# A change to a kernel

A Trainium2 kernel in Tile for eight cores. Each change is traced through the code before it is run; then its result is given, and at the end why.

## The inputs

From the reference program:

~~~python
D_MODEL = 1024
BATCH = 1
SEQ = 1024
DEPTH = 1
CHUNK = 64
N_META = 16
Q_BLOCK = 128
C_CONV = D_MODEL // 2
CONV_K = 31
N_HEADS = D_MODEL // 128
QK_NOPE = 64
QK_ROPE = 32
V_DIM = 64
Q_LORA = 3 * D_MODEL // 8
KV_LORA = D_MODEL // 4
ROPE_THETA = 10000.0
D_ATTN = N_HEADS * V_DIM
D_MIX = C_CONV + D_ATTN
N_IN = 2 * C_CONV + Q_LORA + KV_LORA + QK_ROPE
N_GROUPS = 4
EXPERTS_PER_GROUP = 8
N_EXPERTS = N_GROUPS * EXPERTS_PER_GROUP
TOP_K = 2
D_EXPERT = D_MODEL // 4
MOE_BLOCK = 128
DEEPNORM_ALPHA = (2.0 * DEPTH) ** 0.25
DEEPNORM_BETA = (8.0 * DEPTH) ** -0.25
EPS = 1e-5
NEG_INF = -1e30
kernel_name = 'hybrid_conv_mla_hmoe_deepnorm'
~~~

The reference program's inputs, by name, type and shape, before any split over the cores:

~~~text
x: bfloat16 [1, 1024, 1024]
meta_tokens: bfloat16 [16, 1024]
ln_in_g: bfloat16 [1024]
ln_in_b: bfloat16 [1024]
w_in: bfloat16 [1, 1024, 1696]
conv_w: bfloat16 [1, 31, 512]
conv_b: bfloat16 [1, 512]
conv_ln_g: bfloat16 [1, 512]
conv_ln_b: bfloat16 [1, 512]
q_norm_g: bfloat16 [1, 384]
w_uq: bfloat16 [1, 384, 768]
kv_norm_g: bfloat16 [1, 256]
w_ukv: bfloat16 [1, 256, 1024]
conv_out_g: bfloat16 [1, 512]
attn_out_g: bfloat16 [1, 512]
w_o: bfloat16 [1, 1024, 1024]
ln1_g: bfloat16 [1, 1024]
ln1_b: bfloat16 [1, 1024]
w_rg: bfloat16 [1, 1024, 4]
b_rg: bfloat16 [1, 4]
w_re: bfloat16 [1, 1024, 32]
b_re: bfloat16 [1, 32]
w_gate: bfloat16 [1, 32, 1024, 256]
w_up: bfloat16 [1, 32, 1024, 256]
w_down: bfloat16 [1, 32, 256, 1024]
ln2_g: bfloat16 [1, 1024]
ln2_b: bfloat16 [1, 1024]
~~~

## The kernel

This version passes the check below. Parts that the changes do not touch are left out, as marked.

~~~python
from contextlib import ExitStack
import ml_dtypes
import numpy as np
import concourse.bass as bass
from concourse import mybir
BF = mybir.dt.bfloat16
F32 = mybir.dt.float32
I32 = mybir.dt.int32
U32 = mybir.dt.uint32
ALU = mybir.AluOpType
ACTF = mybir.ActivationFunctionType
AX = mybir.AxisListType
G8 = [list(range(8))]
D = 1024
# ... lines 15 to 22 left out
def _tables():
    half = 16
    inv = 10000.0 ** (-np.arange(half, dtype=np.float64) / half)
    ang = np.arange(1040, dtype=np.float64)[:, None] * inv[None, :]
    c, s = np.cos(ang), np.sin(ang)
    rope = np.concatenate([c, c, -s, s], axis=1).astype(ml_dtypes.bfloat16)
    core = np.zeros((8, 8), np.float32)
# ... lines 30 to 33 left out
            core[p, 4 + g] = p + 8 * g
    eye = np.eye(128)
    tri = (np.arange(128)[:, None] < np.arange(128)[None, :]).astype(np.float64)
    ones = np.ones((128, 128))
    slots = np.tile(np.arange(128)[None, :], (128, 1))
    tok = np.zeros((128, 8, 4))
# ... lines 40 to 46 stand in the diff
    V, S, P, T, SP = nc.vector, nc.scalar, nc.gpsimd, nc.tensor, nc.sync
    rope_np, core_np, consts_np = _tables()
    rope_d = nc.inline_tensor(rope_np, "rope_tab")
    core_d = nc.inline_tensor(core_np, "core_tab")
    consts_d = nc.inline_tensor(consts_np, "const_tab")
    pid = nc.partition_id()
    with ExitStack() as ctx:
        sb = ctx.enter_context(tc.sbuf_pool(name="sb", bufs=1))
        ps = ctx.enter_context(tc.psum_pool(name="ps", bufs=8))
        dr = ctx.enter_context(tc.tile_pool(name="dr", bufs=1, space=bass.MemoryType.DRAM))
# ... lines 57 to 67 stand in the diff
        def small(n=1, dt=F32, p=128):
            cnt[0] += 1
            return sb.tile([p, n], dt, name=f"sm{cnt[0]}")
        def gate(inst, after):
            tc.add_manual_dep(inst.ins, after.ins.name, SYNC, reason="load window")
        xA = et([128, D], BF, "xA")
# ... lines 74 to 86 stand in the diff
        voff = {}
# ... lines 88 to 152 stand in the diff
        S.preload_act_table_set("natural_log_exp_and_others")
        def rsq(var, p=128, ecol=0, n=1):
            r = small(n, p=p)
            l = small(n, p=p)
            S.activation(l[:], var, ACTF.Ln, bias=epst[0:p, ecol:ecol + 1])
            S.activation(r[:], l[:], ACTF.Exp, scale=-0.5)
            return r
        def rsq_newton(var, eps=EPS):
            v = small()
            V.tensor_scalar(out=v[:], in0=var, scalar1=eps, scalar2=None, op0=ALU.add)
# ... lines 163 to 165 left out
            V.tensor_scalar(out=y[:].bitcast(I32), in0=sh[:], scalar1=-1.0, scalar2=float(0x5F3759DF), op0=ALU.mult, op1=ALU.add)
            nh = small()
            V.tensor_scalar(out=nh[:], in0=v[:], scalar1=-0.5, scalar2=None, op0=ALU.mult)
            for _ in range(3):
# ... lines 170 to 172 left out
                V.tensor_scalar(out=y2[:], in0=a[:], scalar1=1.5, scalar2=y[:], op0=ALU.add, op1=ALU.mult)
                y = y2
            return y
        def stats(src, p, n, stt=None):
# ... lines 177 to 183 left out
        vT = st([128, 45], F32, "vT")
# ... lines 185 to 187 left out
        def vcol(nm, k):
            return vT[:, voff[nm] + k:voff[nm] + k + 1]
        xnB = et([16, D], BF, "xnB")
        xnA = et([128, D], BF, "xnA")
        mv = stats(xA, 128, D)
        r = rsq(mv[:, 1:2])
        V.tensor_scalar(out=xnA[:], in0=xA[:], scalar1=mv[:, 0:1], scalar2=r[:], op0=ALU.subtract, op1=ALU.mult)
        mv = stats(xB, 16, D)
        r = rsq(mv[:, 1:2], p=16)
        V.tensor_scalar(out=xnB[:], in0=xB[:], scalar1=mv[:, 0:1], scalar2=r[:], op0=ALU.subtract, op1=ALU.mult)
        wj = bank()
        for _ in range(9):
            T.matmul(wj[:], ident, consts[:, 0:512], start=True, stop=True)
        hT = et([128, 8, 144], BF, "hT")
        hbanks = [bank(BF), bank(BF)]
        for hb in range(2):
            bv = hbanks[hb][:, 0:576].rearrange("p (k n) -> p k n", k=4)
            for kk in range(4):
                k = kk * 2 + hb
                T.transpose(bv[:, kk, 0:128], xnA[:, k * 128:(k + 1) * 128], ident)
                T.transpose(bv[:, kk, 128:144], xnB[:, k * 128:(k + 1) * 128], ident[0:16, 0:16])
        for kk in range(4):
            for hb in range(2):
                bv = hbanks[hb][:, 0:576].rearrange("p (k n) -> p k n", k=4)
                k = kk * 2 + hb
                if hb == 0:
                    V.tensor_scalar(out=hT[:, k, :], in0=bv[:, kk, :], scalar1=vcol("ln_in_g", k), scalar2=vcol("ln_in_b", k),
# ... lines 215 to 239 stand in the diff
        for k in range(8):
            T.matmul(zr[:, 0:32], hT[:, k, 0:128], wqkv[:, k, 640:672], start=(k == 0), stop=(k == 7))
        for k in range(8):
            T.matmul(zr[0:16, 32:64], hT[:, k, 128:144], wqkv[:, k, 640:672], start=(k == 0), stop=(k == 7))
        for j in range(3):
            T.matmul(zr[:, 64:65], sq[:, j * 128:(j + 1) * 128], ones[:, 0:1], start=(j == 0), stop=(j == 2))
        for j in range(2):
            T.matmul(zr[:, 65:66], sqk[:, j, 0:128], ones[:, 0:1], start=(j == 0), stop=(j == 1))
        for j in range(2):
            T.matmul(zr[0:16, 66:67], sqk[:, j, 128:144], ones[:, 0:1], start=(j == 0), stop=(j == 1))
# ... lines 250 to 257 left out
        P.memset(vtok[:], 1.0)
        P.memset(vm[:], 1.0)
        S.activation(qtok[:, 8, 64:96], zr[:, 0:32], ACTF.Copy)
        S.activation(krm[:], zr[0:16, 32:64], ACTF.Copy)
        for hb in range(2):
            b = bank()
            for j in range(3):
                T.matmul(b[:, 0:384], cT[:, j, :], wuq[:, j, hb * 384:(hb + 1) * 384], start=(j == 0), stop=(j == 2))
            src = b[:, 0:384].rearrange("p (h d) -> p h d", h=4)
# ... lines 267 to 272 left out
        V.tensor_tensor(out=ra[:], in0=qtok[:, :, 64:96], in1=rope_t[:, 0:32].unsqueeze(1).broadcast_to([128, 9, 32]), op=ALU.mult)
        V.tensor_tensor(out=rb[:, :, 0:16], in0=qtok[:, :, 80:96], in1=rope_t[:, 32:48].unsqueeze(1).broadcast_to([128, 9, 16]), op=ALU.mult)
        V.tensor_tensor(out=rb[:, :, 16:32], in0=qtok[:, :, 64:80], in1=rope_t[:, 48:64].unsqueeze(1).broadcast_to([128, 9, 16]), op=ALU.mult)
        V.tensor_tensor(out=qtok[:, :, 64:96], in0=ra[:], in1=rb[:], op=ALU.add)
        P.tensor_copy(ktok[:, :, 64:96], qtok[:, 8:9, 64:96].broadcast_to([128, 8, 32]))
        for hb in range(2):
            b = bank()
            for j in range(2):
                T.matmul(b[:], ckT[:, j, 0:128], wukv[:, j, hb * 512:(hb + 1) * 512], start=(j == 0), stop=(j == 1))
            src = b[:].rearrange("p (h d) -> p h d", h=4)
            if hb == 0:
                S.activation(ktok[:, 0:4, 0:64], src[:, :, 0:64], ACTF.Copy, scale=rqk[:, 1:2])
                S.activation(vtok[:, 0:4, 0:64], src[:, :, 64:128], ACTF.Copy, scale=rqk[:, 1:2])
            else:
                V.tensor_scalar(out=ktok[:, 4:8, 0:64], in0=src[:, :, 0:64], scalar1=rqk[:, 1:2], scalar2=None, op0=ALU.mult)
                V.tensor_scalar(out=vtok[:, 4:8, 0:64], in0=src[:, :, 64:128], scalar1=rqk[:, 1:2], scalar2=None, op0=ALU.mult)
        qkT = et([96, 8, 256], BF, "qkT")
        for w, tk in ((0, qtok), (1, ktok)):
            b = bank(BF)
            bv = b[0:96, :].rearrange("p (h n) -> p h n", h=8)
            for h in range(8):
                T.transpose(bv[:, h, :], tk[:, h, :], ident)
            if w == 0:
                S.activation(qkT[:, :, 0:128], bv, ACTF.Copy)
            else:
                V.tensor_copy(qkT[:, :, 128:256], bv)
        qk = et([97, 8, 256], BF, "qk")
        va = et([128, 8, 66], BF, "va")
        V.memset(qk[96:97, :, 128:256], -1.0)
        with tc.collective(replica_groups=G8, shared_outs=[qk[0:96], va[:]], sems=2) as cc:
            s0, s1 = cc.sems
            i0 = cc.remote_dma_broadcast_einops(qk[0:96], qkT[:], remote_sem=s0, rearrange="R P S F -> S P R F")
# ... lines 305 to 313 stand in the diff
        rbm = et([16, 32], BF, "rbm")
        V.tensor_tensor(out=ram[:], in0=krm[:], in1=rope_m[:, 0:32], op=ALU.mult)
        V.tensor_tensor(out=rbm[:, 0:16], in0=krm[:, 16:32], in1=rope_m[:, 32:48], op=ALU.mult)
        V.tensor_tensor(out=rbm[:, 16:32], in0=krm[:, 0:16], in1=rope_m[:, 48:64], op=ALU.mult)
        V.tensor_tensor(out=kmt[:, 64:96], in0=ram[:], in1=rbm[:], op=ALU.add)
        kmT = et([97, 16], BF, "kmT")
        V.memset(kmT[96:97, :], -1.0)
        b = bank(BF)
        T.transpose(b[0:96, 0:16], kmt[:], ident[0:16, 0:16])
        V.tensor_copy(kmT[0:96, :], b[0:96, 0:16])
# ... lines 324 to 329 stand in the diff
        b = bank()
# ... lines 331 to 338 stand in the diff
        def row_max(i):
            mxs = []
            for c in range((i + 4) // 4):
                j0, j1 = c * 4, min(c * 4 + 4, i + 1)
                n = (j1 - j0) * 128
                b = bank()
                T.matmul(b[:, 0:n].rearrange("p (j k) -> p j k", k=128), qk[0:96, i, 0:128], qk[0:96, j0:j1, 128:256], start=True, stop=(j1 != i + 1))
                if j1 == i + 1:
                    T.matmul(b[:, n - 64:n], lo1[:], ng[:], start=False, stop=True)
                mx = small()
                V.tensor_reduce(out=mx[:], in_=b[:, 0:n], axis=AX.X, op=ALU.max)
                mxs.append(mx)
# ... lines 351 to 354 left out
        def max_rows(i0, i1):
            n = i1 - i0
            b = bank()
            for i in range(i0, i1):
                T.matmul(b[96:97, (i - i0) * 128:(i - i0 + 1) * 128], m16[:, i:i + 1], ident, start=True, stop=True)
            S.activation(qk[96:97, i0:i1, 0:128], b[96:97, 0:n * 128].rearrange("p (i n) -> p i n", n=128), ACTF.Copy)
            b = bank()
            for i in range(i0, i1):
                T.matmul(b[0:16, (i - i0) * 128:(i - i0 + 1) * 128], kmT[:], qk[:, i, 0:128], start=True, stop=True)
            S.activation(pm[:, i0:i1, :], b[0:16, 0:n * 128].rearrange("p (i n) -> p i n", n=128), ACTF.Exp, scale=SCALE)
        def attend(i):
            pts = []
            for c in range((i + 4) // 4):
# ... lines 368 to 379 stand in the diff
            for j in range(i + 1):
                T.matmul(ob[:, 0:65], pts[j // 4][:, j % 4, :], va[:, j, 0:65], start=False, stop=(j == i))
            rr = small()
# ... lines 383 to 439 stand in the diff
        V.tensor_scalar(out=cn[:], in0=cps[:], scalar1=mv[:, 0:1], scalar2=r[:], op0=ALU.subtract, op1=ALU.mult)
        V.tensor_tensor(out=cn[:], in0=cn[:], in1=clg_t[:], op=ALU.mult)
        V.tensor_tensor(out=cn[:], in0=cn[:], in1=clb_t[:], op=ALU.add)
        ctn = et([128, 512], BF, "ctn")
        S.activation(ctn[:], cn[:], ACTF.Tanh, scale=0.5)
        cs = et([128, 512], BF, "cs")
        V.scalar_tensor_tensor(out=cs[:], in0=ctn[:], scalar=1.0, in1=cn[:], op0=ALU.add, op1=ALU.mult)
        ssc = small()
        junk = st([128, 512], BF, "junk")
        S.activation(junk[:], cs[:], ACTF.Square, scale=0.5 * 512.0 ** -0.5, accum_out=ssc[:])
        rc = rsq_newton(ssc[:])
        csn = et([128, 512], BF, "csn")
        V.tensor_scalar(out=csn[:], in0=cs[:], scalar1=rc[:], scalar2=0.5 / ALPHA, op0=ALU.mult, op1=ALU.mult)
        cnT = et([128, 512], BF, "cnT")
# ... lines 454 to 463 stand in the diff
            for j in range(4):
                T.matmul(b[:], cnT[:, j * 128:(j + 1) * 128], wo[:, j, hb * 512:(hb + 1) * 512], start=(j == 0), stop=False)
            for k in range(4):
                T.matmul(b[:, k * 128:(k + 1) * 128], hT[:, hb * 4 + k, 0:128], ident, start=False, stop=(k == 3))
            S.activation(base[:, hb * 512:(hb + 1) * 512], b[:], ACTF.Copy)
        wrg = st([128, 8, 36], BF, "wrg")
        b1c = st([128, 8], BF, "b1c")
        V.tensor_copy(b1c[:], vT[:, voff["ln1_b"]:voff["ln1_b"] + 8])
        b = bank()
# ... lines 473 to 480 stand in the diff
        pre = small()
        S.activation(pre[:], lastp[:, 0, 0:1], ACTF.Ln)
        ssn = small()
        S.activation(junk[:], ao[:], ACTF.Square, scale=512.0 ** -0.5, accum_out=ssn[:])
        ro = rsq(ssn[:])
# ... lines 486 to 495 stand in the diff
            b = bank()
            for j in range(4):
                T.matmul(b[:], aT[:, j * 128:(j + 1) * 128], wo[:, 4 + j, hb * 512:(hb + 1) * 512], start=(j == 0), stop=(j == 3))
            hs = slice(hb * 512, (hb + 1) * 512)
            V.scalar_tensor_tensor(out=t1[:, hs], in0=b[:], scalar=roa[:], in1=base[:, hs], op0=ALU.mult, op1=ALU.add)
            V.bn_stats(out=st1[:, 6 * hb:6 * hb + 6], in_=t1[:, hs])
# ... lines 502 to 522 stand in the diff
            for kk in range(4):
                k = hb * 4 + kk
                T.transpose(b[:, kk * 128:(kk + 1) * 128], xn1[:, k * 128:(k + 1) * 128], ident)
            if hb:
                V.tensor_copy(h1T[:, 4:8, :].rearrange("p k n -> p (k n)"), b[:, 0:512])
            else:
                S.activation(h1T[:, 0:4, :].rearrange("p k n -> p (k n)"), b[:, 0:512], ACTF.Copy)
        lg = bank()
        T.matmul(lg[:, 0:36], ones[0:1, :], brow2[:, 0:36], start=True, stop=False)
        T.matmul(lg[:, 0:36], ones[0:1, :], brow2[:, 36:72], start=False, stop=False)
        for k in range(8):
            T.matmul(lg[:, 0:36], h1T[:, k, :], wrg[:, k, :], start=False, stop=(k == 7))
        gm = small()
        V.tensor_reduce(out=gm[:], in_=lg[:, 0:4], axis=AX.X, op=ALU.max)
        pen = small(4)
        V.tensor_scalar(out=pen[:], in0=lg[:, 0:4], scalar1=gm[:], scalar2=NEG, op0=ALU.is_lt, op1=ALU.mult)
        em = st([128, 32], F32, "em")
        V.tensor_tensor(out=em[:].rearrange("p (g e) -> p g e", g=4), in0=lg[:, 4:36].rearrange("p (g e) -> p g e", g=4),
                        in1=pen[:].unsqueeze(2).broadcast_to([128, 4, 8]), op=ALU.add)
        t8 = small(8)
        V.max(out=t8[:], in_=em[:])
        i8 = small(8, U32)
        V.max_index(out=i8[:], in_max=t8[:], in_values=em[:])
# ... lines 546 to 548 left out
        xall = dr.tile([1024, D], BF, name="xall")
        with tc.collective(replica_groups=G8, shared_outs=[eall[:], xall[:]], sems=2) as cc:
            s0, s1 = cc.sems
            i0 = cc.remote_dma_broadcast_einops(eall[:], eid[:], remote_sem=s0, repeat="R p f -> S p R f")
            i1 = cc.remote_dma_broadcast_einops(xall[:], h1[:], remote_sem=s1, repeat="R p f -> S (R p) f")
            cc.wait_inc(s0, i0, acquire=[eall[:]], expected_ns=2000)
            cc.wait_inc(s1, i1, acquire=[xall[:]], expected_ns=8000)
        ngm = small()
        V.tensor_scalar(out=ngm[:], in0=gm[:], scalar1=-1.0, scalar2=None, op0=ALU.mult)
        gex, gsum = small(4), small()
        S.activation(gex[:], lg[:, 0:4], ACTF.Exp, bias=ngm[:], accum_out=gsum[:])
        dv = small()
        V.tensor_tensor(out=dv[:], in0=t8[:, 1:2], in1=t8[:, 0:1], op=ALU.subtract)
        ev = small()
        S.activation(ev[:], dv[:], ACTF.Exp)
        pre2 = small()
        S.activation(pre2[:], ev[:], ACTF.Tanh)
        den = small()
        V.tensor_scalar(out=den[:], in0=ev[:], scalar1=1.0, scalar2=gsum[:], op0=ALU.add, op1=ALU.mult)
        w0 = small()
        V.reciprocal(out=w0[:], in_=den[:])
        w1 = small()
        V.tensor_tensor(out=w1[:], in0=w0[:], in1=ev[:], op=ALU.mult)
        eidu = small(2, U32)
        V.tensor_scalar(out=eidu[:], in0=i8[:, 0:2], scalar1=7, scalar2=7, op0=ALU.bitwise_and, op1=ALU.logical_shift_left)
        eidf = small(2)
        V.tensor_copy(eidf[:], eidu[:])
        pcol = small()
# ... lines 577 to 583 stand in the diff
        for j, dst in ((0, rt), (1, rt1)):
            V.tensor_tensor(out=dst[:], in0=eall[:, :, j:j + 1].broadcast_to([128, 8, 4]),
                            in1=core_t[:, 4:8].unsqueeze(1).broadcast_to([128, 8, 4]), op=ALU.is_equal)
        V.tensor_tensor(out=rt[:], in0=rt[:], in1=rt1[:], op=ALU.add)
        rkp = bank()
        rkv = rkp[:, 0:32].rearrange("p (r g) -> p r g", r=8)
        T.matmul(rkv, tri, rt[:], start=True, stop=False)
        for r_ in range(7):
            T.matmul(rkv[:, r_ + 1:8, :], ones, rt[:, r_:r_ + 1, :].broadcast_to([128, 7 - r_, 4]), start=False, stop=(r_ == 6))
        key = st([128, 8, 4], BF, "key")
        pen2 = st([128, 8, 4], F32, "pen2")
        V.tensor_scalar(out=pen2[:], in0=rt[:], scalar1=-4096.0, scalar2=4096.0, op0=ALU.mult, op1=ALU.add)
# ... lines 596 to 603 stand in the diff
                T.matmul(ixp[:, 0:3], oh[:, r_, :], tokinf[:, r_, 0:3], start=(r_ == 0), stop=(r_ == 7))
            lo4 = small(3)
            V.tensor_copy(lo4[:], ixp[:, 0:3])
            a = small(1, I32)
            V.tensor_tensor(out=a[:], in0=lo4[:, 0:1], in1=lo4[:, 1:2], op=ALU.add)
            vd = small()
            V.tensor_scalar(out=vd[:], in0=lo4[:, 2:3], scalar1=-4096.0, scalar2=4096.0, op0=ALU.mult, op1=ALU.add)
            s_ = small(1, I32)
            V.scalar_tensor_tensor(out=s_[:], in0=lo4[:, 0:1], scalar=lo4[:, 1:2], in1=vd[:], op0=ALU.add, op1=ALU.add)
            gi.append(a)
# ... lines 614 to 621 stand in the diff
            xg = xgs[g]
            xgT = rot.tile([128, 8, 128], BF, name="xgT")
            for hb in range(2):
                b = bank(BF)
                for kk in range(4):
                    k = hb * 4 + kk
                    T.transpose(b[:, kk * 128:(kk + 1) * 128], xg[:, k * 128:(k + 1) * 128], ident)
                dst = xgT[:, hb * 4:hb * 4 + 4, :].rearrange("p k n -> p (k n)")
                if hb:
                    V.tensor_copy(dst, b[:, 0:512])
                else:
                    S.activation(dst, b[:, 0:512], ACTF.Copy)
            gb, ub = bank(), bank()
            for w, pb in ((wg[g], gb), (wu[g], ub)):
                for q in range(2):
                    for k in range(8):
                        T.matmul(pb[:, q * 128:(q + 1) * 128], w[:, k, q * 128:(q + 1) * 128], xgT[:, k, :], start=(k == 0), stop=(k == 7))
            th2 = rot.tile([128, 256], BF, name="th2")
            S.activation(th2[:], gb[:, 0:256], ACTF.Tanh, scale=0.5)
            sg = rot.tile([128, 256], BF, name="sg")
# ... lines 642 to 648 stand in the diff
                    T.matmul(b[:], at[:, j * 128:(j + 1) * 128], wd[g][:, j, hb * 512:(hb + 1) * 512], start=(j == 0), stop=(j == 1))
                if hb == 0:
# ... lines 651 to 657 stand in the diff
        with tc.collective(replica_groups=G8, shared_outs=[rbuf_d[:]], sems=1) as cc:
            (s0,) = cc.sems
            i0 = cc.remote_dma_broadcast_einops(rbuf_d[:], sbuf_d[:], remote_sem=s0, rearrange="R (S p) f -> S (R p) f")
            cc.wait_inc(s0, i0, acquire=[rbuf_d[:]], expected_ns=8000)
        ys = []
        for j in range(2):
            yy = st([128, D], BF, f"yy{j}")
# ... lines 665 to 671 stand in the diff
            hs = slice(hb * 512, (hb + 1) * 512)
            V.scalar_tensor_tensor(out=t2[:, hs], in0=ys[1][:, hs], scalar=w1[:], in1=t2[:, hs], op0=ALU.mult, op1=ALU.add)
            V.bn_stats(out=st2[:, 6 * hb:6 * hb + 6], in_=t2[:, hs])
        mv2 = small(2)
        V.bn_aggr(out=mv2[:], in_=st2[:])
        r2 = rsq(mv2[:, 1:2])
        fo = st([128, D], BF, "fo")
# ... lines 679 to 687 stand in the diff
~~~

## The check

Each version is built for the chip and then run in the instruction-level simulator with its race detector on. The run must end, and the outputs must be finite and agree with the reference within bounds. A version can fail by a data race, a semaphore race, a deadlock, NaN or inf, wrong values, a read of memory that it has not written, or a refusal by the build. The simulator fills memory that was never written with NaN and refuses most reads of bytes that still belong to an earlier tile. Tile gives a tile its slot at its first write; tiles of one tag take their slots in the order in which the code first writes them, while other ready work may be reordered; a deadlock over slots is found when the kernel is built.

## Change 1, to the kernel above

~~~diff
--- before.py
+++ after.py
@@ -40,7 +40,8 @@
     tok[:, :, 0] = np.arange(128)[:, None]
     tok[:, :, 1] = 128 * np.arange(8)[None, :]
     tok[:, :, 2] = 1.0
-    consts = np.concatenate([eye, tri, ones, slots, tok.reshape(128, 32)], axis=1).astype(ml_dtypes.bfloat16)
+    eye2 = np.concatenate([np.eye(64), np.eye(64)], axis=0)
+    consts = np.concatenate([eye, tri, ones, slots, tok.reshape(128, 32), eye2], axis=1).astype(ml_dtypes.bfloat16)
     return rope, core, consts
 def kernel(tc, ins, outs):
     nc = tc.nc
@@ -57,11 +58,10 @@
         ectx = ctx.enter_context(ExitStack())
         ea = ectx.enter_context(tc.sbuf_pool(name="ea", bufs=1))
         rot = ectx.enter_context(tc.sbuf_pool(name="rot", bufs=2))
-        late = []
         def bank(dt=F32):
             return ps.tile([128, 512 if dt == F32 else 1024], dt, name="bank", tag="bank")
         def st(shape, dt, name):
-            return (late[0] if late else sb).tile(shape, dt, name=name)
+            return sb.tile(shape, dt, name=name)
         def et(shape, dt, name):
             return ea.tile(shape, dt, name=name)
         cnt = [0]
@@ -74,13 +74,14 @@
         xB = et([16, D], BF, "xB")
         SP.dma_start(out=xA[:], in_=ins["x"][0])
         S.dma_start(out=xB[:], in_=ins["meta_tokens"][:, :])
-        consts = st([128, 544], BF, "consts")
+        consts = st([128, 608], BF, "consts")
         S.dma_start(out=consts[:], in_=consts_d[:, :])
         ident = consts[:, 0:128]
         tri = consts[:, 128:256]
         ones = consts[:, 256:384]
         iot = consts[:, 384:512]
         tokinf = consts[:, 512:544].rearrange("p (r c) -> p r c", r=8)
+        eye2 = consts[:, 544:608]
         vecs = et([45, 128], BF, "vecs")
         rows = [("ln_in_g", 8), ("ln_in_b", 8), ("q_norm_g", 3), ("kv_norm_g", 2),
                 ("conv_out_g", 4), ("attn_out_g", 4), ("ln1_g", 8), ("ln1_b", 8)]
@@ -88,65 +89,80 @@
         o = 0
         for nm, n in rows:
             src = ins[nm][:] if nm.startswith("ln_in") else ins[nm][0]
-            S.dma_start(out=vecs[o:o + n, :], in_=src.rearrange("(k p) -> k p", p=128))
+            SP.dma_start(out=vecs[o:o + n, :], in_=src.rearrange("(k p) -> k p", p=128))
             voff[nm] = o
             o += n
         w_in = ins["w_in"][0].rearrange("(k p) n -> p k n", p=128)
         wqkv = et([128, 8, 672], BF, "wqkv")
         for q in range(4):
             SP.dma_start(out=wqkv[:, 2 * q:2 * q + 2, :], in_=w_in[:, 2 * q:2 * q + 2, 1024:1696])
-        cwr = et([31, 512], BF, "cwr")
-        S.dma_start(out=cwr[:], in_=ins["conv_w"][0])
         rope_t = st([128, 64], BF, "rope_t")
-        S.dma_start(out=rope_t[:], in_=rope_d[bass.ds(pid * 128 + 16, 128), :])
-        rope_m = st([16, 64], BF, "rope_m")
-        S.dma_start(out=rope_m[:], in_=rope_d[0:16, :])
-        core_t = st([128, 8], F32, "core_t")
-        S.dma_start(out=core_t[:], in_=core_d[bass.ds(pid, 1), :].broadcast_to([128, 8]))
-        crow = et([1, 512], BF, "crow")
-        S.dma_start(out=crow[:], in_=ins["conv_b"][0:1, :])
-        brow = st([1, 36], BF, "brow")
-        S.dma_start(out=brow[:, 0:4], in_=ins["b_rg"][0:1, :])
-        S.dma_start(out=brow[:, 4:36], in_=ins["b_re"][0:1, :])
+        SP.dma_start(out=rope_t[:], in_=rope_d[bass.ds(pid * 128 + 16, 128), :])
         wuq = et([128, 3, 768], BF, "wuq")
         SP.dma_start(out=wuq[:], in_=ins["w_uq"][0].rearrange("(k p) n -> p k n", p=128))
         wukv = et([128, 2, 1024], BF, "wukv")
         SP.dma_start(out=wukv[:], in_=ins["w_ukv"][0].rearrange("(k p) n -> p k n", p=128))
-        wukvh = et([128, 2, 128], BF, "wukvh")
-        SP.dma_start(out=wukvh[:], in_=ins["w_ukv"][0].rearrange("(k p) n -> p k n", p=128)[:, :, bass.ds(pid * 128, 128)])
+        cw2 = et([16, 128], BF, "cw2")
+        P.memset(cw2[:], 0.0)
+        SP.dma_start(out=cw2[0:15].rearrange("j (t c) -> j t c", t=2),
+                     in_=ins["conv_w"][0][0:30].rearrange("(j t) c -> j t c", t=2)[:, :, bass.ds(pid * 64, 64)])
+        SP.dma_start(out=cw2[15:16, 0:64], in_=ins["conv_w"][0][30:31, bass.ds(pid * 64, 64)])
+        crow = et([1, 64], BF, "crow")
+        SP.dma_start(out=crow[:], in_=ins["conv_b"][0:1, bass.ds(pid * 64, 64)])
+        rope_m = st([16, 64], BF, "rope_m")
+        SP.dma_start(out=rope_m[:], in_=rope_d[0:16, :])
+        core_t = st([128, 8], F32, "core_t")
+        SP.dma_start(out=core_t[:], in_=core_d[bass.ds(pid, 1), :].broadcast_to([128, 8]))
+        brow = st([1, 36], BF, "brow")
+        SP.dma_start(out=brow[:, 0:4], in_=ins["b_rg"][0:1, :])
+        SP.dma_start(out=brow[:, 4:36], in_=ins["b_re"][0:1, :])
         wag = et([128, 8, 1024], BF, "wag")
-        SP.dma_start(out=wag[:, 0:2, :], in_=w_in[:, 0:2, 0:1024])
-        after_a2a1 = []
-        for q in range(1, 4):
-            after_a2a1.append(SP.dma_start(out=wag[:, 2 * q:2 * q + 2, :], in_=w_in[:, 2 * q:2 * q + 2, 0:1024]))
-        def btab(pool, nm, n, src):
-            t = pool.tile([128, n], BF, name=nm)
+        for q in range(4):
+            SP.dma_start(out=wag[:, 2 * q:2 * q + 2, :], in_=w_in[:, 2 * q:2 * q + 2, 0:1024])
+        def btab(nm, n, src):
+            t = st([128, n], BF, nm)
             return t, SP.dma_start(out=t[:], in_=src.broadcast_to([128, n]))
-        clg_t, _ = btab(ea, "clg_t", 512, ins["conv_ln_g"][0:1, :])
-        clb_t, _ = btab(ea, "clb_t", 512, ins["conv_ln_b"][0:1, :])
+        clg_t, _ = btab("clg_t", 512, ins["conv_ln_g"][0:1, :])
+        clb_t, _ = btab("clb_t", 512, ins["conv_ln_b"][0:1, :])
+        paced = []
+        def plo(out, in_):
+            d = SP.dma_start(out=out, in_=in_)
+            if len(paced) >= 2:
+                gate(d, paced[-2])
+            paced.append(d)
+            return d
         wo = st([128, 8, D], BF, "wo")
-        for q in range(4):
-            SP.dma_start(out=wo[:, 2 * q:2 * q + 2, :], in_=ins["w_o"][0].rearrange("(k p) n -> p k n", p=128)[:, 2 * q:2 * q + 2, :])
         wr = st([128, 8, 36], BF, "wr")
-        SP.dma_start(out=wr[:, :, 0:4], in_=ins["w_rg"][0].rearrange("(k p) n -> p k n", p=128))
-        SP.dma_start(out=wr[:, :, 4:36], in_=ins["w_re"][0].rearrange("(k p) n -> p k n", p=128))
-        g1_t, _ = btab(sb, "g1_t", D, ins["ln1_g"][0:1, :])
-        b1_t, _ = btab(sb, "b1_t", D, ins["ln1_b"][0:1, :])
-        wg = [st([128, 8, 256], BF, f"wg{g}") for g in range(3)]
-        wu = [st([128, 8, 256], BF, f"wu{g}") for g in range(3)]
-        wd = [st([128, 2, D], BF, f"wd{g}") for g in range(3)]
-        def load_expert(g):
-            e = pid + 8 * g
-            return [SP.dma_start(out=wg[g][:].unsqueeze(1), in_=ins["w_gate"][0].rearrange("e (k p) f -> p e k f", p=128)[:, bass.ds(e, 1)]),
-                    SP.dma_start(out=wu[g][:].unsqueeze(1), in_=ins["w_up"][0].rearrange("e (k p) f -> p e k f", p=128)[:, bass.ds(e, 1)]),
-                    SP.dma_start(out=wd[g][:].unsqueeze(1), in_=ins["w_down"][0].rearrange("e (k p) f -> p e k f", p=128)[:, bass.ds(e, 1)])]
-        w_dma = [load_expert(g) for g in range(3)]
+        g1_t = st([128, D], BF, "g1_t")
+        b1_t = st([128, D], BF, "b1_t")
+        g2_t = st([128, D], BF, "g2_t")
+        b2_t = st([128, D], BF, "b2_t")
+        wg = [st([128, 8, 256], BF, f"wg{g}") for g in range(4)]
+        wu = [st([128, 8, 256], BF, f"wu{g}") for g in range(4)]
+        wd = [st([128, 2, D], BF, f"wd{g}") for g in range(4)]
         sbuf_d = dr.tile([1024, D], BF, name="sbuf_d")
         rbuf_d = dr.tile([1024, D], BF, name="rbuf_d")
         zt = st([128, D], BF, "zt")
         P.memset(zt[:], 0.0)
+        def load_expert(g):
+            e = pid + 8 * g
+            return [plo(wg[g][:].unsqueeze(1), ins["w_gate"][0].rearrange("e (k p) f -> p e k f", p=128)[:, bass.ds(e, 1)]),
+                    plo(wu[g][:].unsqueeze(1), ins["w_up"][0].rearrange("e (k p) f -> p e k f", p=128)[:, bass.ds(e, 1)]),
+                    plo(wd[g][:].unsqueeze(1), ins["w_down"][0].rearrange("e (k p) f -> p e k f", p=128)[:, bass.ds(e, 1)])]
+        first_paced = [plo(wo[:, 2 * q:2 * q + 2, :], ins["w_o"][0].rearrange("(k p) n -> p k n", p=128)[:, 2 * q:2 * q + 2, :])
+                       for q in range(4)][0]
+        plo(wr[:, :, 0:4], ins["w_rg"][0].rearrange("(k p) n -> p k n", p=128))
+        plo(wr[:, :, 4:36], ins["w_re"][0].rearrange("(k p) n -> p k n", p=128))
+        plo(g1_t[:], ins["ln1_g"][0:1, :].broadcast_to([128, D]))
+        plo(b1_t[:], ins["ln1_b"][0:1, :].broadcast_to([128, D]))
+        load_expert(0)
+        mix_loads = load_expert(1)[0]
+        load_expert(2)
         for r_ in range(8):
-            SP.dma_start(out=sbuf_d[r_ * 128:(r_ + 1) * 128, :], in_=zt[:])
+            plo(sbuf_d[r_ * 128:(r_ + 1) * 128, :], zt[:])
+        ffn_loads = load_expert(3)[0]
+        plo(g2_t[:], ins["ln2_g"][0:1, :].broadcast_to([128, D]))
+        plo(b2_t[:], ins["ln2_b"][0:1, :].broadcast_to([128, D]))
         epst = st([128, 2], F32, "epst")
         V.memset(epst[:, 0:1], EPS)
         V.memset(epst[:, 1:2], EPS / (ALPHA * ALPHA))
@@ -215,25 +231,22 @@
                                     op0=ALU.mult, op1=ALU.add)
                 else:
                     S.activation(hT[:, k, :], bv[:, kk, :], ACTF.Identity, bias=vcol("ln_in_b", k), scale=vcol("ln_in_g", k))
-        for j in range(3):
-            P.tensor_scalar(out=wuq[:, j, :], in0=wuq[:, j, :], scalar1=vcol("q_norm_g", j), scalar2=None, op0=ALU.mult)
-        for j in range(2):
-            P.tensor_scalar(out=wukv[:, j, :], in0=wukv[:, j, :], scalar1=vcol("kv_norm_g", j), scalar2=None, op0=ALU.mult)
-            P.tensor_scalar(out=wukvh[:, j, :], in0=wukvh[:, j, :], scalar1=vcol("kv_norm_g", j), scalar2=None, op0=ALU.mult)
         zq = bank()
         zk = bank()
         for j in range(3):
             for k in range(8):
                 T.matmul(zq[:, j * 128:(j + 1) * 128], wqkv[:, k, j * 128:(j + 1) * 128], hT[:, k, 0:128], start=(k == 0), stop=(k == 7))
         cT = et([128, 3, 128], BF, "cT")
-        V.tensor_copy(cT[:].rearrange("p j n -> p (j n)"), zq[:, 0:384])
+        for j in range(3):
+            V.tensor_scalar(out=cT[:, j, :], in0=zq[:, j * 128:(j + 1) * 128], scalar1=vcol("q_norm_g", j), scalar2=None, op0=ALU.mult)
         sq = et([128, 672], BF, "sq")
         S.activation(sq[:, 0:384], zq[:, 0:384], ACTF.Square, scale=384.0 ** -0.5)
         for j in range(2):
             for k in range(8):
                 T.matmul(zk[:, j * 144:(j + 1) * 144], wqkv[:, k, 384 + j * 128:512 + j * 128], hT[:, k, :], start=(k == 0), stop=(k == 7))
         ckT = et([128, 2, 144], BF, "ckT")
-        V.tensor_copy(ckT[:].rearrange("p j n -> p (j n)"), zk[:, 0:288])
+        for j in range(2):
+            V.tensor_scalar(out=ckT[:, j, :], in0=zk[:, j * 144:(j + 1) * 144], scalar1=vcol("kv_norm_g", j), scalar2=None, op0=ALU.mult)
         S.activation(sq[:, 384:672], zk[:, 0:288], ACTF.Square, scale=256.0 ** -0.5)
         sqk = sq[:, 384:672].rearrange("p (j n) -> p j n", j=2)
         zr = bank()
@@ -305,9 +318,38 @@
             i1 = cc.remote_dma_broadcast_einops(va[:], vtok[:], remote_sem=s1, rearrange="R P S F -> S P R F")
             cc.wait_inc(s0, i0, acquire=[qk[0:96]], expected_ns=2500)
             cc.wait_inc(s1, i1, acquire=[va[:]], expected_ns=3000)
+        uA, uG = bank(), bank()
+        for pb, off in ((uG, 512), (uA, 0)):
+            for k in range(8):
+                T.matmul(pb[:], hT[:, k, 0:128], wag[:, k, off:off + 512], start=(k == 0), stop=(k == 7))
+        th = et([128, 512], F32, "th")
+        S.activation(th[:], uG[:], ACTF.Tanh, scale=0.5)
+        ut = et([128, 512], BF, "ut")
+        V.scalar_tensor_tensor(out=ut[:], in0=th[:], scalar=1.0, in1=uA[:], op0=ALU.add, op1=ALU.mult)
+        uS = et([64, 8, 128], BF, "uS")
+        for hb in range(2):
+            b = bank(BF)
+            bv = b[0:64, 0:512].rearrange("p (s n) -> p s n", s=4)
+            for kk in range(4):
+                T.transpose(bv[:, kk, :], ut[:, (hb * 4 + kk) * 64:(hb * 4 + kk) * 64 + 64], ident)
+            if hb:
+                V.tensor_copy(uS[:, 4:8, :], bv)
+            else:
+                S.activation(uS[:, 0:4, :], bv, ACTF.Copy)
+        U = et([128, 1056], BF, "U")
+        P.memset(U[:, 0:30], 0.0)
+        P.memset(U[:, 1052:1056], 0.0)
+        Ulo = U[0:64, 30:1054].rearrange("p (r n) -> p r n", r=8)
+        Uhi = U[64:128, 29:1053].rearrange("p (r n) -> p r n", r=8)
+        with tc.collective(replica_groups=G8, shared_outs=[Ulo, Uhi], sems=2) as cc:
+            s0, s1 = cc.sems
+            i0 = cc.remote_dma_broadcast_einops(Ulo, uS[:], remote_sem=s0, rearrange="R P S F -> S P R F")
+            i1 = cc.remote_dma_broadcast_einops(Uhi, uS[:], remote_sem=s1, rearrange="R P S F -> S P R F")
+            cc.wait_inc(s0, i0, acquire=[Ulo], expected_ns=2500)
+            cc.wait_inc(s1, i1, acquire=[Uhi], expected_ns=3000)
         mk = bank()
         for j in range(2):
-            T.matmul(mk[0:16, 0:128], ckT[:, j, 128:144], wukvh[:, j, :], start=(j == 0), stop=(j == 1))
+            T.matmul(mk[0:16, 0:128], ckT[:, j, 128:144], wukv[:, j, bass.ds(pid * 128, 128)], start=(j == 0), stop=(j == 1))
         V.tensor_scalar(out=kmt[:, 0:64], in0=mk[0:16, 0:64], scalar1=rm[:], scalar2=None, op0=ALU.mult)
         V.tensor_scalar(out=vm[:, 0:64], in0=mk[0:16, 64:128], scalar1=rm[:], scalar2=None, op0=ALU.mult)
         ram = et([16, 32], BF, "ram")
@@ -324,6 +366,9 @@
         lo1 = st([1, 128], BF, "lo1")
         V.memset(lo1[:], 0.0)
         V.memset(lo1[:, 0:64], 1.0)
+        hi1 = st([1, 128], BF, "hi1")
+        V.memset(hi1[:], 1.0)
+        V.memset(hi1[:, 0:64], 0.0)
         ng = st([1, 64], BF, "ng")
         V.memset(ng[:], NEG)
         mmeta = st([128, 8], F32, "mmeta")
@@ -331,8 +376,7 @@
         for i in range(8):
             T.matmul(b[:, i * 16:(i + 1) * 16], qk[0:96, i, 0:128], kmT[0:96, :], start=True, stop=True)
         first_attn = V.tensor_reduce(out=mmeta[:], in_=b[:, 0:128].rearrange("p (i k) -> p i k", i=8), axis=AX.X, op=ALU.max)
-        for d_ in after_a2a1:
-            gate(d_, first_attn)
+        gate(first_paced, first_attn)
         m16 = st([128, 8], BF, "m16")
         pm = et([16, 8, 128], BF, "pm")
         os_ = et([128, 8, 64], BF, "os_")
@@ -368,12 +412,12 @@
                 j0, j1 = c * 4, min(c * 4 + 4, i + 1)
                 bb = bank()
                 for j in range(j0, j1):
-                    T.matmul(bb[:, (j - j0) * 128:(j - j0 + 1) * 128], qk[:, j, 128:256], qk[:, i, 0:128], start=True, stop=True)
+                    T.matmul(bb[:, (j - j0) * 128:(j - j0 + 1) * 128], qk[:, j, 128:256], qk[:, i, 0:128], start=True, stop=(j != i))
+                    if j == i:
+                        T.matmul(bb[:, (j - j0) * 128:(j - j0) * 128 + 64], hi1[:], ng[:], start=False, stop=True)
                 pt = rot.tile([128, 4, 128], BF, name="pt", bufs=5)
                 n = j1 - j0
                 S.activation(pt[:, 0:n, :], bb[:, 0:n * 128].rearrange("p (j n) -> p j n", n=128), ACTF.Exp, scale=SCALE)
-                if j1 == i + 1:
-                    P.memset(pt[64:128, i - j0, 0:64], 0.0)
                 pts.append(pt)
             ob = bank()
             T.matmul(ob[:, 0:65], pm[:, i, :], vm[:, 0:65], start=True, stop=False)
@@ -383,57 +427,56 @@
             V.reciprocal(out=rr[:], in_=ob[:, 64:65])
             V.tensor_scalar(out=os_[:, i, :], in0=ob[:, 0:64], scalar1=rr[:], scalar2=None, op0=ALU.mult)
             return pts[-1]
-        for i0, i1 in ((0, 4), (4, 6), (6, 8)):
-            for i in range(i0, i1):
+        def maxes(i0, i1):
+            for i in reversed(range(i0, i1)):
                 row_max(i)
             max_rows(i0, i1)
-        for i in range(8):
+        maxes(6, 8)
+        maxes(4, 6)
+        lastp = attend(7)
+        attend(6)
+        maxes(0, 4)
+        for i in (5, 4, 3, 2, 1, 0):
             lastp = attend(i)
         ao = st([128, 512], BF, "ao")
         aov = ao[:].rearrange("p (h d) -> p h d", h=8)
-        uh = et([128, 4, 32], BF, "uh")
-        uall = et([128, 8, 128], BF, "uall")
-        cwT = et([128, 4, 32], F32, "cwT")
-        b = bank(BF)
-        for ct in range(4):
-            T.transpose(b[:, ct * 32:ct * 32 + 31], cwr[:, ct * 128:(ct + 1) * 128], ident[0:31, 0:31])
-        V.tensor_scalar(out=cwT[:, :, 0:31], in0=b[:, 0:128].rearrange("p (c k) -> p c k", c=4)[:, :, 0:31],
-                        scalar1=0.5, scalar2=None, op0=ALU.mult)
-        diag = et([128, 4, 31, 128], BF, "diag")
-        for ct in range(4):
-            for k in range(31):
-                eng = V if ((ct * 31 + k) % 3 == 0) else P
-                eng.tensor_scalar(out=diag[:, ct, k, :], in0=ident, scalar1=cwT[:, ct, k:k + 1], scalar2=None, op0=ALU.mult)
-        uT = et([128, 4, 160], BF, "uT")
-        um = et([128, 4, 16], BF, "um")
-        for ct in range(4):
-            ba = bank()
-            for half, off in ((1, 512), (0, 0)):
-                for k in range(8):
-                    T.matmul(ba[:, half * 144:half * 144 + 144], wag[:, k, off + ct * 128:off + (ct + 1) * 128], hT[:, k, :],
-                             start=(k == 0), stop=(k == 7))
-            th = rot.tile([128, 144], F32, name="th")
-            S.activation(th[:], ba[:, 144:288], ACTF.Tanh, scale=0.5)
-            V.scalar_tensor_tensor(out=uT[:, ct, 32:160], in0=th[:, 0:128], scalar=1.0, in1=ba[:, 0:128], op0=ALU.add, op1=ALU.mult)
-            V.scalar_tensor_tensor(out=um[:, ct, :], in0=th[:, 128:144], scalar=1.0, in1=ba[:, 128:144], op0=ALU.add, op1=ALU.mult)
-        V.tensor_copy(uh[:], uT[:, :, 128:160])
-        with tc.collective(replica_groups=G8, shared_outs=[uall[:]], sems=1) as cc:
-            (s0,) = cc.sems
-            i0 = cc.remote_dma_broadcast_einops(uall[:], uh[:].rearrange("p c n -> p (c n)"), remote_sem=s0, repeat="R P F -> S P R F")
-            cc.wait_inc(s0, i0, acquire=[uall[:]], expected_ns=2500)
         with tc.collective(replica_groups=G8, shared_outs=[aov], sems=1) as cc:
             (s0,) = cc.sems
             i0 = cc.remote_dma_broadcast_einops(aov, os_[:], remote_sem=s0, rearrange="R P S F -> S P R F")
             cc.wait_inc(s0, i0, acquire=[aov], expected_ns=2500)
-        V.tensor_scalar(out=uT[:, :, 0:32], in0=uall[:, bass.ds((pid + 7) % 8, 1), :].rearrange("p o (c n) -> p (o c) n", n=32),
-                        scalar1=core_t[:, 1:2], scalar2=None, op0=ALU.mult)
-        V.scalar_tensor_tensor(out=uT[:, :, 16:32], in0=um[:], scalar=core_t[:, 0:1], in1=uT[:, :, 16:32], op0=ALU.mult, op1=ALU.add)
+        cwT = et([128, 16], BF, "cwT")
+        b = bank(BF)
+        T.transpose(b[:, 0:16], cw2[:], ident[0:16, 0:16])
+        V.tensor_scalar(out=cwT[:], in0=b[:, 0:16], scalar1=0.5, scalar2=None, op0=ALU.mult)
+        dg = et([128, 16, 64], BF, "dg")
+        V.tensor_tensor(out=dg[:], in0=eye2.unsqueeze(1).broadcast_to([128, 16, 64]),
+                        in1=cwT[:].unsqueeze(2).broadcast_to([128, 16, 64]), op=ALU.mult)
+        b = bank()
+        wown = et([128, 2, 8, 2, 64], BF, "wown")
+        for h in range(2):
+            P.tensor_copy(wown[:, h], wag[:, :, bass.ds(pid * 64 + 512 * h, 64)].unsqueeze(2).broadcast_to([128, 8, 2, 64]))
+        for h in range(2):
+            for k in range(8):
+                T.matmul(b[:, h * 16:h * 16 + 16], wown[:, h, k].rearrange("p r c -> p (r c)"),
+                         hT[:, k, 128:144], start=(k == 0), stop=(k == 7))
+        thm = et([128, 16], F32, "thm")
+        S.activation(thm[:], b[:, 16:32], ACTF.Tanh, scale=0.5)
+        V.scalar_tensor_tensor(out=U[0:64, 14:30], in0=thm[0:64], scalar=1.0, in1=b[0:64, 0:16], op0=ALU.add, op1=ALU.mult)
+        V.scalar_tensor_tensor(out=U[64:128, 13:29], in0=thm[64:128], scalar=1.0, in1=b[64:128, 0:16], op0=ALU.add, op1=ALU.mult)
         cps = bank()
-        T.matmul(cps[:], ones[0:1, :], crow[:], start=True, stop=False)
-        for ct in range(4):
-            rg = cps[:, ct * 128:(ct + 1) * 128]
-            for k in range(31):
-                T.matmul(rg, uT[:, ct, 2 + k:130 + k], diag[:, ct, k, :], start=False, stop=(ct == 3 and k == 30))
+        T.matmul(cps[:].rearrange("p (i c) -> p i c", i=8), ones[0:1, :], crow[:].unsqueeze(1).broadcast_to([1, 8, 64]), start=True, stop=False)
+        for i in range(8):
+            for j in range(16):
+                T.matmul(cps[:, i * 64:(i + 1) * 64], U[:, i * 128 + 2 * j:i * 128 + 2 * j + 128], dg[:, j, :],
+                         start=False, stop=(i == 7 and j == 15))
+        co = et([128, 512], BF, "co")
+        S.activation(co[:], cps[:], ACTF.Copy)
+        cps = et([128, 512], BF, "ctok")
+        cpv = cps[:].rearrange("p (s c) -> p s c", s=8)
+        with tc.collective(replica_groups=G8, shared_outs=[cpv], sems=1) as cc:
+            (s0,) = cc.sems
+            i0 = cc.remote_dma_broadcast_einops(cpv, co[:].rearrange("p (i c) -> p i c", i=8), remote_sem=s0, rearrange="R P S F -> S P R F")
+            cc.wait_inc(s0, i0, acquire=[cpv], expected_ns=2500)
         mv = stats(cps, 128, 512)
         r = rsq_newton(mv[:, 1:2])
         cn = et([128, 512], BF, "cn")
@@ -454,10 +497,8 @@
         b = bank(BF)
         for j in range(4):
             T.transpose(b[:, j * 128:(j + 1) * 128], csn[:, j * 128:(j + 1) * 128], ident)
-        S.activation(cnT[:], b[:, 0:512], ACTF.Copy)
-        for j in range(8):
-            nm = ("conv_out_g", j) if j < 4 else ("attn_out_g", j - 4)
-            V.tensor_scalar(out=wo[:, j, :], in0=wo[:, j, :], scalar1=vcol(*nm), scalar2=None, op0=ALU.mult)
+        for j in range(4):
+            S.activation(cnT[:, j * 128:(j + 1) * 128], b[:, j * 128:(j + 1) * 128], ACTF.Copy, scale=vcol("conv_out_g", j))
         base = st([128, D], F32, "base")
         for hb in range(2):
             b = bank()
@@ -473,8 +514,7 @@
         T.matmul(b[0:1, 0:36], ones[0:1, 0:1], brow[:], start=True, stop=False)
         for k in range(8):
             T.matmul(b[0:1, 0:36], b1c[:, k:k + 1], wr[:, k, :], start=False, stop=(k == 7))
-        for k in range(8):
-            V.tensor_scalar(out=wrg[:, k, :], in0=wr[:, k, :], scalar1=vcol("ln1_g", k), scalar2=None, op0=ALU.mult)
+        V.tensor_tensor(out=wrg[:], in0=wr[:], in1=vT[:, voff["ln1_g"]:voff["ln1_g"] + 8].unsqueeze(2).broadcast_to([128, 8, 36]), op=ALU.mult)
         brow2 = st([1, 72], BF, "brow2")
         V.tensor_copy(brow2[:, 0:36], b[0:1, 0:36])
         V.tensor_tensor(out=brow2[:, 36:72], in0=b[0:1, 0:36], in1=brow2[:, 0:36], op=ALU.subtract)
@@ -486,10 +526,17 @@
         roa = small()
         V.tensor_scalar(out=roa[:], in0=ro[:], scalar1=1.0 / ALPHA, scalar2=None, op0=ALU.mult)
         aT = st([128, 512], BF, "aT")
-        b = bank(BF)
-        for j in range(4):
-            T.transpose(b[:, j * 128:(j + 1) * 128], ao[:, j * 128:(j + 1) * 128], ident)
-        V.tensor_copy(aT[:], b[:, 0:512])
+        for hb in range(2):
+            b = bank(BF)
+            for j in (2 * hb, 2 * hb + 1):
+                js = slice(j * 128, (j + 1) * 128)
+                T.transpose(b[:, (j % 2) * 128:(j % 2 + 1) * 128], ao[:, js], ident)
+            for j in (2 * hb, 2 * hb + 1):
+                js = slice(j * 128, (j + 1) * 128)
+                if hb:
+                    S.activation(aT[:, js], b[:, (j % 2) * 128:(j % 2 + 1) * 128], ACTF.Copy, scale=vcol("attn_out_g", j))
+                else:
+                    V.tensor_scalar(out=aT[:, js], in0=b[:, (j % 2) * 128:(j % 2 + 1) * 128], scalar1=vcol("attn_out_g", j), scalar2=None, op0=ALU.mult)
         t1 = st([128, D], F32, "t1")
         st1 = small(12)
         for hb in range(2):
@@ -502,21 +549,15 @@
         mv1 = small(2)
         V.bn_aggr(out=mv1[:], in_=st1[:])
         r1 = rsq(mv1[:, 1:2], ecol=1)
-        ectx.close()
-        lp = ctx.enter_context(tc.sbuf_pool(name="lp", bufs=1, reuse_waits="tile"))
-        late.append(lp)
-        rot = ctx.enter_context(tc.sbuf_pool(name="rot2", bufs=2, reuse_waits="tile"))
-        wg.append(st([128, 8, 256], BF, "wg3"))
-        wu.append(st([128, 8, 256], BF, "wu3"))
-        wd.append(st([128, 2, D], BF, "wd3"))
-        w_dma.append(load_expert(3))
-        g2_t, _ = btab(lp, "g2_t", D, ins["ln2_g"][0:1, :])
-        b2_t, _ = btab(lp, "b2_t", D, ins["ln2_b"][0:1, :])
         xn1 = st([128, D], BF, "xn1")
-        V.tensor_scalar(out=xn1[:], in0=t1[:], scalar1=mv1[:, 0:1], scalar2=r1[:], op0=ALU.subtract, op1=ALU.mult)
+        nmr = small()
+        V.tensor_scalar(out=nmr[:], in0=mv1[:, 0:1], scalar1=r1[:], scalar2=-1.0, op0=ALU.mult, op1=ALU.mult)
+        S.activation(xn1[:, 512:1024], t1[:, 512:1024], ACTF.Identity, bias=nmr[:], scale=r1[:])
+        xn1_i = V.tensor_scalar(out=xn1[:, 0:512], in0=t1[:, 0:512], scalar1=mv1[:, 0:1], scalar2=r1[:], op0=ALU.subtract, op1=ALU.mult)
         h1 = st([128, D], BF, "h1")
-        P.tensor_tensor(out=h1[:], in0=xn1[:], in1=g1_t[:], op=ALU.mult)
-        P.tensor_tensor(out=h1[:], in0=h1[:], in1=b1_t[:], op=ALU.add)
+        for eng, a, b_ in ((V, 0, 640), (P, 640, 1024)):
+            eng.tensor_tensor(out=h1[:, a:b_], in0=xn1[:, a:b_], in1=g1_t[:, a:b_], op=ALU.mult)
+            eng.tensor_tensor(out=h1[:, a:b_], in0=h1[:, a:b_], in1=b1_t[:, a:b_], op=ALU.add)
         h1T = st([128, 8, 128], BF, "h1T")
         for hb in range(2):
             b = bank(BF)
@@ -577,7 +618,7 @@
         V.tensor_copy(pcol[:], tokinf[:, 0, 0:1])
         bidx = small(2, I32)
         V.tensor_scalar(out=bidx[:], in0=eidf[:], scalar1=pcol[:], scalar2=None, op0=ALU.add)
-        ah1 = st([128, D], F32, "ah1")
+        ah1 = base
         P.tensor_scalar(out=ah1[:], in0=h1[:], scalar1=ALPHA, scalar2=None, op0=ALU.mult)
         rt = st([128, 8, 4], BF, "rt")
         rt1 = st([128, 8, 4], BF, "rt1")
@@ -596,8 +637,8 @@
         V.tensor_tensor(out=key[:], in0=rkv, in1=pen2[:], op=ALU.add)
         gi, si = [], []
         for g in range(4):
-            oh = rot.tile([128, 8, 128], BF, name="oh")
-            V.tensor_tensor(out=oh[:], in0=key[:, :, g:g + 1].broadcast_to([128, 8, 128]),
+            oh = wqkv[:].rearrange("p k n -> p (k n)")[:, g * 1024:(g + 1) * 1024].rearrange("p (r n) -> p r n", r=8)
+            V.tensor_tensor(out=oh, in0=key[:, :, g:g + 1].broadcast_to([128, 8, 128]),
                             in1=iot.unsqueeze(1).broadcast_to([128, 8, 128]), op=ALU.is_equal)
             ixp = bank()
             for r_ in range(8):
@@ -614,8 +655,8 @@
             si.append(s_)
         xgs = []
         for g in range(4):
-            xg = rot.tile([128, D], BF, name="xg", bufs=4)
-            P.indirect_dma_start(out=xg[:], out_offset=None, in_=xall[:],
+            xg = wag[:, g, :]
+            P.indirect_dma_start(out=xg, out_offset=None, in_=xall[:],
                                  in_offset=bass.IndirectOffsetOnAxis(ap=gi[g][:, 0:1], axis=0))
             xgs.append(xg)
         for g in range(4):
@@ -642,7 +683,7 @@
             V.scalar_tensor_tensor(out=sg[:], in0=th2[:], scalar=1.0, in1=gb[:, 0:256], op0=ALU.add, op1=ALU.mult)
             at = rot.tile([128, 256], BF, name="at")
             V.scalar_tensor_tensor(out=at[:], in0=sg[:], scalar=0.5, in1=ub[:, 0:256], op0=ALU.mult, op1=ALU.mult)
-            yt = rot.tile([128, D], BF, name="yt", bufs=4)
+            yt = wag[:, 4 + g, :]
             for hb in range(2):
                 b = bank()
                 for j in range(2):
@@ -651,7 +692,7 @@
                     S.activation(yt[:, 0:512], b[:], ACTF.Copy)
                 else:
                     V.tensor_copy(yt[:, 512:1024], b[:])
-            P.indirect_dma_start(out=sbuf_d[:], out_offset=bass.IndirectOffsetOnAxis(ap=si[g][:, 0:1], axis=0), in_=yt[:], in_offset=None,
+            P.indirect_dma_start(out=sbuf_d[:], out_offset=bass.IndirectOffsetOnAxis(ap=si[g][:, 0:1], axis=0), in_=yt, in_offset=None,
                                  bounds_check=1023, oob_is_err=False)
         pre3 = small()
         S.activation(pre3[:], epst[:, 0:1], ACTF.Ln)
@@ -665,7 +706,7 @@
             P.indirect_dma_start(out=yy[:], out_offset=None, in_=rbuf_d[:],
                                  in_offset=bass.IndirectOffsetOnAxis(ap=bidx[:, j:j + 1], axis=0))
             ys.append(yy)
-        t2 = st([128, D], F32, "t2")
+        t2 = t1
         st2 = small(12)
         V.scalar_tensor_tensor(out=t2[:], in0=ys[0][:], scalar=w0[:], in1=ah1[:], op0=ALU.mult, op1=ALU.add)
         for hb in range(2):
@@ -679,9 +720,9 @@
         V.tensor_scalar(out=fo[:], in0=t2[:], scalar1=mv2[:, 0:1], scalar2=r2[:], op0=ALU.subtract, op1=ALU.mult)
         V.tensor_tensor(out=fo[:], in0=fo[:], in1=g2_t[:], op=ALU.mult)
         V.tensor_tensor(out=fo[:], in0=fo[:], in1=b2_t[:], op=ALU.add)
-        fall = st([128, 8, D], BF, "fall")
+        fall = dr.tile([1024, D], BF, name="fall")
         with tc.collective(replica_groups=G8, shared_outs=[fall[:]], sems=1) as cc:
             (s0,) = cc.sems
-            i0 = cc.remote_dma_broadcast_einops(fall[:], fo[:], remote_sem=s0, repeat="R p f -> S p R f")
+            i0 = cc.remote_dma_broadcast_einops(fall[:], fo[:], remote_sem=s0, repeat="R p f -> S (R p) f")
             cc.wait_inc(s0, i0, acquire=[fall[:]])
-        SP.dma_start(out=outs[0][0].rearrange("(r p) f -> p r f", p=128), in_=fall[:])
+        SP.dma_start(out=outs[0][0], in_=fall[:])
~~~

### Trace

1. The diff, hunk by hunk.
   - `consts` grows to 608 columns with `eye2`. `late` goes.
   - Loads move to SP. `cwr` and `wukvh` go; `cw2` [16,128] and a 64-wide `crow` come. `plo` paces loads; all four experts sit in `sb`.
   - Norm gains move from `wuq`/`wukv` to `cT`/`ckT`.
   - GLU moves up: `uA`, `uG`, `uS`, `U` [128,1056] and a two-semaphore collective. `mk` reads `wukv` at `pid * 128`.
   - `hi1` is added, the gate moves to `first_paced`, a mask matmul replaces the memset of `pt`, and the attend order is reversed.
   - Convolution runs by channel: `cwT`, `dg`, `wown`, `thm`, `cps`, `co`, `ctok`.
   - Gains go onto `cnT` and `aT`; `wrg` becomes one instruction.
   - `ectx.close()` goes; `xn1` and `h1` are split.
   - `ah1`, `t2`, `oh`, `xg` and `yt` alias older tiles. `fall` goes to DRAM.

2. Constants and `cw2`. The width is 128·4 + 32 + 64 = 608, so `eye2 = consts[:, 512+32:608]` is the new block. `cw2[j, t*64+c]` is tap 2j+t: rows 0..14 hold taps 0..29, and row 15's first half holds tap 30. The second half of row 15 is zero from `P.memset(cw2[:], 0.0)`. Every byte read by `T.transpose(b[:, 0:16], cw2[:], ...)` is written.

3. Gains. `sq` still squares `zq` and `zk` unscaled, so the RMS statistics are unchanged. `ckT[:, j, :]` scales all 144 columns, meta tokens included. Each V instruction has one PSUM input. The product with the unscaled weights is the old one.

4. Does pacing close a cycle? `first_paced` is element [0], the first `wo` load, gated on `first_attn`. Later loads wait on the load two before. `first_attn` needs `qk`, `kmT` and thus `wqkv`, `wukv`, `rope_m`, all issued on SP before the paced loads. None depends on a paced load.

5. `U` indices. `Ulo` covers columns 30..1053 and `Uhi` 29..1052. Token t is at 30+t below and 29+t above. For block i and pair j the stationary slice starts at i·128+2j. Its low half gives token n−30+2j, its high half n−30+(2j+1), which are the taps of `dg[:, j, :]`. First trip i=0, j=0 reads 0..127; a middle one, i=4, j=8, reads 528..655; the last, i=7, j=15, reads 926..1053. High column 1053 is outside `Uhi`, but `P.memset(U[:, 1052:1056], 0.0)` wrote it. Meta tokens go to low 14..29 and high 13..28, and lower columns are zero.

6. Can the memset meet incoming data, since it covers high columns 29 and 1052 and low 1052..1053? The memsets precede `shared_outs=[Ulo, Uhi]` in the program, and these are tracked writes to the announced region; a collective sends ready signals to its peers. Reads follow `wait_inc(..., acquire=[Ulo])` and `acquire=[Uhi]`. The later V writes to 14:30 and 13:29 touch neither received range.

7. Meta part. `wown[:, h, k]` repeats 64 channels twice, so each half of the 128 outputs holds a copy, `a` in columns 0:16 and gate in 16:32. The groups run one after the other: the second `start` clears bits, not data, as the Trainium skill's page "PSUM — Partial Sum Buffer" states. In `cps` the bias matmul starts all 512 columns and the 128 others accumulate.

8. Mask. For j == i, `hi1` (ones at keys 64..127) times `ng` adds NEG to queries 0..63. The preceding matmul with `start=True` set those columns' bits, so it adds. Finite scores plus a value of −1e30 size, scaled, give Exp = 0, matching the removed memset.

9. Order of maxima. `maxes(6, 8)` and `maxes(4, 6)` fill `qk[96:97, 4:8]` and `pm` before `attend(7)`, `attend(6)`. `maxes(0, 4)` comes before 5..0. Each query block finds its own row.

10. Who reads `lastp` now? The preload stands unchanged: `S.activation(pre[:], lastp[:, 0, 0:1], ACTF.Ln)`. Before, `lastp` came from `attend(7)`: `pts[-1]` held key blocks 4..7, and slot 0 was block 4, unmasked, all positive. Now the last trip is `attend(0)`: one tile, slot 0 is j = 0 = i, the diagonal block. Column 0 is query 0, and partitions 64..127 are its masked keys. By step 8 these are exactly 0, so Ln gets 0 in 64 partitions and `pre` receives −inf. This holds on every core and schedule.

11. Does anything absorb it? No bias is given, unlike `bias=epst` in `rsq`. `pre` appears nowhere else in the printed lines, so no output carries the infinity. It is still an infinity made on the way in a tile the kernel writes.

12. Space, in bytes per partition.
    - `sb`: 49152 experts, 16384 `wo`, 8192 + 2048 tables, 8192 `t1` and `base`, 2048 `zt`, 12288 for `xn1`, `h1`, `h1T`, `fo`, `yy`, and about 9000 others.
    - `ea`: 16384 `wag`, 10752 `wqkv`, 8704 `wuq`/`wukv`, 4096 `wown`, and some 48000 others.
    - `rot`: 5120 + 4096 + 3072.
    - The sum is near 207000 against about 212992. It is close, and with hidden tiles an exact total cannot be formed.

13. Aliases. `oh` uses 4096 of `wqkv`'s 5376 columns, last slice 3072:4096. `xg` takes `wag` rows 0..3 and `yt` rows 4..7, all disjoint. Their earlier readers are tracked accesses to the same tiles. `t2 = t1` is rewritten after `xn1`, and `ah1 = base` after `t1`.

14. Tail. `nmr` is −mean·r, right for Identity. `cnT` and `aT` scale by per-partition channel gains, replacing the scaling of `wo`. `fall` [1024, D] is read after its acquire.

15. Weighing. Convolution, masks and aliases follow through. Space is tight but not shown to overflow. The certain event is the Ln of exact zeros in step 10, which on every schedule gives −inf in `pre`. The remaining doubt is whether an infinity in a dead tile is counted. The forecast is a failure by inf on the way.

Verdict before the run: it produces NaN or inf (chance of passing: 31 in 100).

### Result

The version produced NaN or inf.

~~~text
concourse.bass_interp.WorkerFailure: Worker process crashed during simulation: 1 (exit code 1), 2 (exit code 1), 3 (exit code 1), 4 (exit code 1), 5 (exit code 1), 6 (exit code 1), 7 (exit code 1), 8 (exit code 1)
Worker 1 raised bass_rust.NonfiniteError: dt.bfloat16@pt_756_set:[[512, 128], [1, 1]]_acted has 64 nonfinite elements, 50%
(The other workers' errors are in this exception's `raised`, and on stderr.)
~~~

## Trying a fix

Step 10 found this fault: the bfloat16 tile `pt_756` in the message is `lastp`, its 128 single elements are slot 0, column 0, and the 64 nonfinite ones, 50%, are the masked keys. One repair is to read an unmasked column of the same last tile.

~~~diff
--- before.py
+++ after.py
@@ -520,5 +520,5 @@
         V.tensor_tensor(out=brow2[:, 36:72], in0=b[0:1, 0:36], in1=brow2[:, 0:36], op=ALU.subtract)
         pre = small()
-        S.activation(pre[:], lastp[:, 0, 0:1], ACTF.Ln)
+        S.activation(pre[:], lastp[:, 0, 64:65], ACTF.Ln)
         ssn = small()
         S.activation(junk[:], ao[:], ACTF.Square, scale=512.0 ** -0.5, accum_out=ssn[:])
~~~

Column 64 is query 64 of block 0. The mask matmul covers only queries 0..63, so all 128 keys keep a positive exponential and Ln stays finite. The preload still follows the last attention tile, and no tile or wait is added. An exponential could underflow only with an extreme score, which the old column risked as well. What weighs more is a second fault behind the first, in the new convolution or the aliased tiles. Chance of passing: 82 in 100.

The patched version passed the check.

The run confirms that reading query 64 lets the kernel end with outputs within bounds; the patched version was not run on a chip. The patch cures the fault: Ln now meets unmasked weights, and the preload still follows `attend(0)`. It gives up no part of the change. Keeping the tile of `attend(1)`, whose slot 0 is unmasked, would also serve, but would drop that order; so a repair does not need the last tile. The space total is settled by the build. The other hunks passed only together, so none is proven alone.

## Why change 1 failed

The deciding rule is that a nonfinite activation result stops the run, even in a tile that no printed line reads; it comes from the message. Before the change `lastp` came from `attend(7)`, whose slot 0 is block 4, unmasked, and that protected the Ln. Only the simulator's check objects: no printed line reads `pre` again, so no printed line carries the infinity to an output.

The trace in hindsight. The forecast was right, and step 10 decided it. Step 15's doubt, whether an infinity in a tile nobody reads counts, is settled for an activation's result: it does. Step 12 rested on unprinted tiles and an estimate; the version was built and simulated, so the space doubt is settled. Steps 5 to 9, 13 and 14 are supported by the pass of the patched version, which differs in one line.

To carry over. When a change reverses a loop or moves masking, check every later reader of the value the last trip leaves behind, dummy activations included: an Ln with no positive bias over softmax weights must not meet a masked zero.
